# A change to a kernel

A Trainium2 kernel in raw Bass. Each change is traced through the code before it is run; then its result is given, and at the end why.

## The inputs

From the reference program:

~~~python
D_MODEL = 2048
BATCH = 1
SEQ = 256
DEPTH = 4
CHUNK = 64
Q_BLOCK = 128
N_MIXERS = 3
N_A = (DEPTH + 2) // 3
N_B = (DEPTH + 1) // 3
N_C = DEPTH // 3
PLE_DIM = 256
ROPE_THETA = 10000.0
EPS = 1e-6
DA_HEAD_DIM = 128
DA_V_DIM = 2 * DA_HEAD_DIM
DA_HEADS = D_MODEL // DA_V_DIM
DA_WIDTH = DA_HEADS * DA_V_DIM
MLA_NOPE = 128
MLA_ROPE = 64
MLA_V = 128
MLA_HEADS = D_MODEL // MLA_V
MLA_Q_RANK = 512
MLA_KV_RANK = 512
MLA_WIDTH = MLA_HEADS * MLA_V
LRU_WIDTH = D_MODEL
LRU_BLOCKS = 8
LRU_BLOCK = LRU_WIDTH // LRU_BLOCKS
CONV_WIDTH = 4
LRU_C = 8.0
F32 = jnp.float32
DEPTH_2 = 2
N_A_LAYERS = DEPTH_2 // 2
N_B_LAYERS = DEPTH_2 - N_A_LAYERS
SSD_EXPAND = 2
SSD_D_INNER = SSD_EXPAND * D_MODEL
SSD_HEAD_DIM = 64
SSD_N_HEADS = SSD_D_INNER // SSD_HEAD_DIM
SSD_N_GROUPS = 8
SSD_HEADS_PER_GROUP = SSD_N_HEADS // SSD_N_GROUPS
SSD_D_STATE = 128
SSD_CONV_W = 4
SSD_CHUNK = 256
SSD_BC_DIM = SSD_N_GROUPS * SSD_D_STATE
SSD_CONV_DIM = SSD_D_INNER + 2 * SSD_BC_DIM
def setup_inputs(seed=0):
    out = dict(first_inputs(seed))
    for name, value in second_inputs(seed + 1).items():
        if name != "x":
            out[name + "_2"] = value
    return out
def setup_inputs(seed=0):
    import zlib
    import numpy as np
    out = dict(_drawn_inputs(seed))
    spreads = {}
    factors = {'a_lambda_k1': 5.25,
     'a_lambda_q2': 3.025,
     'b_cq_norm': 8.0,
     'b_ckv_norm': 8.0,
     'b_q_nope_norm': 8.0,
     'b_q_rope_norm': 8.0,
     'b_k_nope_norm': 8.0,
     'b_k_rope_norm': 8.0,
     'c_b_a': 41.33,
     'c_b_x': 8.0,
     'ple_norm': 3.669,
     'ada_b_2': 8.0,
     'ln_g_2': 3.936,
     'ln_b_2': 4.018,
     'a_conv_b_2': 8.0,
     'a_D_2': 64.0,
     'a_norm_g_2': 26.151}
    for name, (base, spread) in spreads.items():
        noise = np.random.default_rng([zlib.crc32(name.encode()), seed]).standard_normal(out[name].shape)
        drawn = base * np.exp(spread * noise) if base else spread * noise
        out[name] = __import__('jax').numpy.asarray(drawn.astype(out[name].dtype))
    for name, factor in factors.items():
        out[name] = (out[name] * factor).astype(out[name].dtype)
    return out
~~~

## The kernel

This version passes the check below. Parts that the changes do not touch are left out, as marked.

~~~python
from contextlib import ExitStack, contextmanager
import math
import numpy as np
import concourse.bass as bass
from concourse import mybir
F32 = mybir.dt.float32
F32R = mybir.dt.float32r
I32 = mybir.dt.int32
ALU = mybir.AluOpType
ACT = mybir.ActivationFunctionType
AX = mybir.AxisListType
MUL, ADD, SUB, MAX, MIN = ALU.mult, ALU.add, ALU.subtract, ALU.max, ALU.min
P = 128
SEQ = 256
# ... lines 15 to 23 left out
S_GROUPS = 8
# ... lines 25 to 36 left out
VEC = {}
# ... lines 38 to 42 left out
CONST_PARTS = [("avg_model", P), ("avg_512", P), ("ones", P), ("ident", P),
               ("avg_256", P), ("avg_128", P), ("avg_64", P), ("swap_128", P), ("swap_64", P), ("mask", 3 * P), ("causal", P), ("pick", 64),
               ("inv_128", 1), ("inv_64", 1), ("eps_6", 1), ("eps_5", 1), ("slopes", 24)]
CON = {}
_at = 0
for _name, _n in CONST_PARTS:
    CON[_name] = _at
    _at += _n
NCON = _at
# ... lines 52 to 99 left out
class Steps:
    def __init__(self, counts, who):
        self.k, self.i, self.per, self.bank = {}, None, {}, 0
        self.counts, self.who = counts, who
    def at(self, name, more=0):
        k = self.k.get(name, 0) + more
        n = self.per.get(name, 0)
        if self.i is None or n == 0:
            return max(k, 0)
        return self.i * n + k
    def next(self, name, n=1):
        self.k[name] = self.k.get(name, 0) + n
        return self.at(name)
# ... lines 113 to 134 left out
def _program(nc, ctx, t, counts):
    def sb(name, shape, dt=F32):
        return ctx.enter_context(nc.sbuf_tensor(name, shape, dt))
    def sem(name):
        return ctx.enter_context(nc.semaphore(name))
# ... lines 140 to 147 left out
    con = sb("con", [P, NCON])
# ... lines 149 to 160 left out
    def view(at, *shape):
        n = int(np.prod(shape))
        assert at + n <= scratch.shape[1], (at + n, scratch.shape)
        v = scratch[:, at:at + n]
        if len(shape) == 2:
            v = v.rearrange("p (a b) -> p a b", a=shape[0])
        if len(shape) == 3:
            v = v.rearrange("p (a b c) -> p a b c", a=shape[0], b=shape[1])
        return v
    G = [ctx.enter_context(nc.psum_tensor(f"g{n}", [P, 512], F32)) for n in range(2)]
    bN = ctx.enter_context(nc.psum_tensor("norm_bank", [P, 512], F32))
    bR = ctx.enter_context(nc.psum_tensor("rope_bank", [P, 512], F32))
    bT = ctx.enter_context(nc.psum_tensor("turn_bank", [P, 512], F32))
    bS = [ctx.enter_context(nc.psum_tensor(f"score_bank{n}", [P, 512], F32)) for n in range(2)]
    bO = ctx.enter_context(nc.psum_tensor("out_bank", [P, 512], F32))
    pos_in, tail_in, vec_in, con_in = sem("pos_in"), sem("tail_in"), sem("vec_in"), sem("con_in")
    h_in = [sem(f"h_in{n}") for n in range(4)]
    p_in = sem("p_in")
    landed = [sem(f"landed{n}") for n in range(RAW)]
    hi_ready, lo_ready = sem("hi_ready"), sem("lo_ready")
    half_used = sem("half_used")
    tile_done, tile_taken = sem("tile_done"), sem("tile_taken")
    x_hi, x_lo = sem("x_hi"), sem("x_lo")
    res_ready = sem("res_ready")
    squared, summed, out_summed = sem("squared"), sem("summed"), sem("out_summed")
    norm_summed, factor_ready = sem("norm_summed"), sem("factor_ready")
    rot_done, rot_read = sem("rot_done"), sem("rot_read")
    swapped = [sem("swapped0"), sem("swapped1")]
    scaled, cos_done, roped = sem("scaled"), sem("cos_done"), sem("roped")
    turn_done, turn_read = sem("turn_done"), sem("turn_read")
    scored, score_read, maxed, exped = sem("scored"), sem("score_read"), sem("maxed"), sem("exped")
    weighted, mixed, mixed_read, y_ready = sem("weighted"), sem("mixed"), sem("mixed_read"), sem("y_ready")
    clamped, sig_ready = sem("clamped"), sem("sig_ready")
    trig_in, trig_out = sem("trig_in"), sem("trig_out")
    lam_in, lam_sum, lam_exp, lam_ready = sem("lam_in"), sem("lam_sum"), sem("lam_exp"), sem("lam_ready")
    p_ready, p_hi_ready, proj_done = sem("p_ready"), sem("p_hi_ready"), sem("proj_done")
    sq_head = sem("sq_head")
    dve_step, act_step = sem("dve_step"), sem("act_step")
    act_passed, pool_passed = sem("act_passed"), sem("pool_passed")
    soft_in, soft_out = sem("soft_in"), sem("soft_out")
    gates_in, gates_out, chain_in, chain_out = sem("gates_in"), sem("gates_out"), sem("chain_in"), sem("chain_out")
    gated, conv_done = sem("gated"), sem("conv_done")
    split_hi, split_lo = sem("split_hi"), sem("split_lo")
    group_done, group_read = sem("group_done"), sem("group_read")
# ... lines 205 to 211 stand in the diff
    pool_step, scaled_h = sem("pool_step"), sem("scaled_h")
    ln_shift, ln_go, ln_sq, mod_x = sem("ln_shift"), sem("ln_go"), sem("ln_sq"), sem("mod_x")
    ln_square, ln_var, ln_z = sem("ln_square"), sem("ln_var"), sem("ln_z")
    d_in, scratch_free = sem("d_in"), sem("scratch_free")
    out_ready, stored = sem("out_ready"), sem("stored")
    def K(name, n=None, rows=P):
        a = CON[name]
        w = dict(CONST_PARTS)[name] if n is None else n
        return con[0:rows, a:a + w]
    def V(name, j=0):
        a = VEC[name]
        return vec[:, a + j:a + j + 1]
    at = 0
    qs = view(at, 3, SEQ); at += 3 * SEQ
    sqh = view(at, 2, SEQ); at += 2 * SEQ
    qn = view(at, 2, SEQ); at += 2 * SEQ
    qr = view(at, 4, SEQ); at += 4 * SEQ
    t2 = view(at, 2, SEQ); at += 2 * SEQ
    vs = view(at, 2, SEQ); at += 2 * SEQ
    vtok = view(at, 2, 256); at += 512
    gz = view(at, 2, SEQ); at += 2 * SEQ
    zc = view(at, 2, SEQ); at += 2 * SEQ
    sm = view(at, 2, 384); at += 768
    pt = sm[:, 1]
    yo = view(at, 512); at += 512
    zg = view(8 * SEQ, 2, SEQ)
    sg = view(10 * SEQ, 2, SEQ)
    p_raw = sq[:]
    proj_first = [[bR, bN, bS[0], bS[1]], [bS[0], bS[1], bR, bN], [bS[0], bS[1], bR, bN], [bR, bN, bS[0], bS[1]]]
# ... lines 241 to 246 left out
    bsk = view(7 * SEQ, 2, SEQ)
    b_pe = view(9 * SEQ, SEQ)
    b_t2 = view(10 * SEQ, SEQ)
    b_kpe = view(11 * SEQ, SEQ)
    bsq = view(12 * SEQ, 3, SEQ)
    b_yo = view(12 * SEQ, 512)
    b_sm = view(15 * SEQ, 2, 384)
    b_vtok = view(15 * SEQ + 768, 2, 2, P)
    b_gz = view(15 * SEQ + 1280, 2, SEQ)
    b_zc = view(15 * SEQ + 1792, 2, SEQ)
    b_rq, b_rkv = view(24 * SEQ, SEQ), view(25 * SEQ, SEQ)
    b_cs = view(0, 2, SEQ)
    b_csq = view(15 * SEQ, 8, SEQ)
    xc = view(0, DT, SEQ)
    xbp = rsn.rearrange("p a b -> p (a b)")[:, 0:528].rearrange("p (a b) -> p a b", a=2)
    rg = view(DT * SEQ, 4, SEQ)
    ig = view(20 * SEQ, 4, SEQ)
    c_gz, c_zc = view(24 * SEQ, 2, SEQ), [cos_b[:], sin_b[:]]
    soft = view(25 * SEQ, 3, DT)
    c_half = tiny[:, 20:21]
    group_banks = (bR, bT, bO, bN)
    def group_tile(n):
        return group_banks[n // 2][:, n % 2 * SEQ:(n % 2 + 1) * SEQ]
    s_dx = view(0, 4, SEQ)
    s_z = view(4 * SEQ, 4, SEQ)
    s_y = view(8 * SEQ, 4, SEQ)
    s_xdt = view(12 * SEQ, 2, 4, P)
    s_cb = view(16 * SEQ, 384)
    s_tok = view(16 * SEQ + 384, 4, P)
# ... lines 276 to 281 stand in the diff
    s_xv = [rstd[:], vec[:, 0:SEQ]]
    ln_c = view(0, DT, SEQ)
    ln_a, ln_b = vec[:, 0:DT], vec[:, DT:2 * DT]
    d_q, d_k, d_v = view(0, 3, SEQ), view(3 * SEQ, 3, SEQ), view(6 * SEQ, 3, SEQ)
    d_vtok = view(9 * SEQ, 3, 2, P)
    d_s = view(12 * SEQ, 3, 384)
    d_mat = view(12 * SEQ + 1152, 3, 384)
    d_gz, d_zc = cos_a, sin_a
    ple_acc = [view((2 + n) * SEQ, SEQ) for n in range(2)]
    s_acc = [cos_b[:], con[:, CON["avg_256"] + 768:CON["avg_256"] + 1024]]
    d_acc = [view((21 + n) * SEQ, SEQ) for n in range(2)]
    block = ctx.enter_context(nc.Block())
    @block.sync
    def _(sp):
        c = Steps(counts, "sp")
        small = CON["pick"]
        sp.dma_start(scratch[:, 0:SEQ].bitcast(I32), t["positions"].to_broadcast([P, SEQ])).then_inc(pos_in, 16)
        sp.dma_start(con[:, small:], t["consts"][:, small:]).then_inc(tail_in, 16)
        sp.dma_start(vec[:], t["vecs"]).then_inc(vec_in, 16)
        for n in range(4):
            sp.dma_start(h[:, 4 * n:4 * n + 4], t["x"][:, 4 * n:4 * n + 4]).then_inc(h_in[n], 16)
        swaps = list(SWAPS)
        def swap_until(body, step):
            while swaps and (swaps[0][0], 2) < (body, step):
                _, value, n = swaps.pop(0)
                sp.wait_ge(scaled, value)
                sp.dma_start(qr[0:64, n], qn[64:P, n % 2]).then_inc(swapped[n % 2], 16)
                sp.dma_start(qr[64:P, n], qn[0:64, n % 2]).then_inc(swapped[n % 2], 16)
        for n, (_, _, at) in enumerate(LOADS):
# ... lines 311 to 321 left out
            if n == 0:
                sp.dma_start(con[:, 0:small], t["consts"][:, 0:small]).then_inc(con_in, 16)
# ... lines 324 to 328 left out
    def _(pe):
# ... lines 330 to 336 left out
        def tile(w, blocks, hi, lo, ks, fresh=False, arriving=0):
            pe.wait_ge(tile_taken, c.at("tile", 0 if fresh else -1))
            g = G[c.bank][:, 0:SEQ]
            c.bank ^= 1
# ... lines 341 to 353 left out
        def norm(mats, srcs, need, value, bank=bN):
            pe.wait_ge(factor_ready, c.at("norm"))
            pe.wait_ge(need, value)
            for n, s in enumerate(srcs):
                last = pe.matmul(bank[:, 0:SEQ], mats, s, start=n == 0, stop=n == len(srcs) - 1)
# ... lines 359 to 367 left out
        def model_norm(bank=bN):
            norm(K("avg_model"), [acc[:]], summed, c.next("sum", DT), bank)
        def rotate(buf, swap, n=1):
            pe.wait_ge(rot_read, c.at("rot"))
            pe.wait_ge(scaled, c.next("scaled", n))
            pe.matmul(bR[:, 0:SEQ], swap, buf, start=True, stop=True).then_inc(rot_done, 1)
# ... lines 374 to 384 left out
        def two_square_tiles(hi, lo):
            ws = [slot(), slot()]
            pe.wait_ge(tile_taken, c.at("tile"))
            for n in range(SLOT):
# ... lines 389 to 391 left out
                for e, w in enumerate(ws):
                    g = G[c.bank ^ e][:, 0:SEQ]
# ... lines 394 to 402 left out
        def mod_columns(accs, fresh=False):
# ... lines 404 to 407 left out
            for e in range(2):
                last = pe.matmul(G[c.bank][:, SEQ + e:SEQ + e + 1], a[:, e * P:(e + 1) * P], K("ones", 1), start=True, stop=True)
# ... lines 410 to 413 left out
        def begin_tile():
            c.next("tile")
            pe.wait_ge(tile_taken, c.at("tile", -2))
            g = G[c.bank][:, 0:SEQ]
            c.bank ^= 1
            return g
        def part(begun, hi, lo, first, last, at=0, length=SLOT):
# ... lines 421 to 433 left out
        def proj_half(layer, half, w, tiles, s):
            for n in tiles:
# ... lines 436 to 484 left out
        def a_norm_out():
            pe.wait_ge(turn_read, c.at("turn"))
            pe.wait_ge(out_summed, c.next("out_summed"))
            pe.matmul(bT[:, 0:SEQ], K("avg_256"), yo[:, 0:SEQ], start=True, stop=True).then_inc(norm_summed, 1)
            c.next("norm")
        def a_head(hi, lo, prev, first):
            for j in range(8):
# ... lines 492 to 496 left out
                if c.k["slot"] == 2:
                    pe.wait_ge(lam_in, 1)
                    pe.matmul(bS[0][:, 0:4], K("ones"), tiny[:, 0:4], start=True, stop=True).then_inc(lam_sum, 1)
# ... lines 500 to 509 left out
                if j == 7:
# ... lines 511 to 513 left out
                    for s in range(2):
                        q, k = qr[:, s], qr[:, 2 + s]
                        pe.matmul(bS[s][:, 0:P], q[:, 0:P], k[:, 0:P], start=True, stop=True)
                        pe.matmul(bS[s][:, P:3 * P], q[:, P:SEQ], k, start=True, stop=True).then_inc(scored, 1)
# ... lines 518 to 546 left out
        def b_pair(hi, lo, prev, columns=False):
            c.bank = 0
# ... lines 549 to 571 left out
            for s in range(2):
                r = slice(64 * s, 64 * s + 64)
                for u, v, w_ in ((0, P, P), (P, 3 * P, SEQ)):
                    q = slice(u, u + P)
                    pe.matmul(bS[s][:, u:v], bq[:, s, q], bk[:, s, 0:w_], start=True, stop=False)
                    last = pe.matmul(bS[s][:, u:v], b_pe[r, q], b_kpe[r, 0:w_], start=False, stop=True)
                last.then_inc(scored, 1)
            c.next("score_read", 2)
        def b_turn_weights():
            turn([b_sm[:, 0, n * P:(n + 1) * P] for n in range(3)], weighted, c.next("weighted"))
            pe.wait_ge(rot_read, c.at("rot"))
            for n in range(3):
                last = pe.transpose(bR[:, n * P:(n + 1) * P], b_sm[:, 1, n * P:(n + 1) * P], K("ident"))
# ... lines 585 to 629 left out
        def c_group(g):
            w = slot()
            pe.wait_ge(split_lo, g + 1)
            if g:
                pe.wait_ge(group_read, 8 * g)
            else:
                pe.wait_ge(factor_ready, c.at("norm"))
            for n in range(8):
                if n == 4:
                    second_half()
                for e in range(2):
                    k = 4 * (g % 2) + 2 * (n // 4) + e
                    wh, wl = [a[w][:, (2 * n + e) * P:(2 * n + e + 1) * P] for a in (w_hi, w_lo)]
                    pe.matmul(group_tile(n), wh, c_hi[:, k], start=e == 0, stop=False)
                    pe.matmul(group_tile(n), wh, c_lo[:, k], start=False, stop=False)
                    last = pe.matmul(group_tile(n), wl, c_hi[:, k], start=False, stop=e == 1)
                if n == 3:
                    last.then_inc(half_used, 1)
            last.then_inc(group_done, 1)
        def layer_c(layer, x, y):
            for s, (kind, n) in enumerate(C_ORDER):
                if kind == "group":
                    c_group(n)
                else:
                    square_tiles(*x, arriving=DT if s == 0 else 0)
                if s == 0:
                    model_norm()
            pe.wait_ge(p_ready, c.next("p"))
# ... lines 658 to 670 stand in the diff
            pe.wait_ge(s_y_ready, c.at("yd", -1))
            e = s_e[m % 2]
            for hh in range(2):
                r = slice(64 * hh, 64 * hh + 64)
                o = bO[r, 0:SEQ]
                pe.matmul(o, s_xdt[:, 0, m, r], e[:, hh, 0:SEQ], start=True, stop=False)
                last = pe.matmul(o[:, P:SEQ], s_xdt[:, 1, m, r], e[:, hh, SEQ:384], start=False, stop=True)
            last.then_inc(yd_done, 1)
# ... lines 679 to 686 stand in the diff
            norm(K("avg_512"), [acc[:]], s_sum, c.next("s_sum", 4))
        def s_turn_steps():
            turn([s_dt[:, 0:P], s_dt[:, P:SEQ], s_ac[:, 0:P], s_ac[:, P:SEQ]], dt_ready, 1)
        def s_group(g):
            turned = c.at("turn")
            for n in range(10):
                square_tiles(p_hi, p_lo)
                if g == 0 and n == 3:
                    s_turn_steps()
                if n == 0 and g in (3, 5):
                    mod_columns(s_acc)
                if g:
                    s_previous(g - 1, n, turned)
                if 4 <= n <= 7:
                    x = s_xv[n % 2]
                    turn([x[:, 0:P], x[:, P:SEQ]], gluon, c.next("gluon", 3 if n == 4 else 1))
                if n == 7:
                    pe.wait_ge(cb_read, c.at("cb"))
                    b, q = s_bc
# ... lines 706 to 713 stand in the diff
            turned = c.at("turn")
            for s in range(8):
                w = slot()
                for e in range(2):
                    tile(w, range(8 * e, 8 * e + 8), q_hi, q_lo, range(8 * (i % 2), 8 * (i % 2) + 8))
                if tail:
                    s_previous(S_GROUPS - 1, s, turned)
                if s == 4 and i < 2:
                    mod_columns(s_acc)
        def norm_tile(n):
            if n == 0:
                pe.wait_ge(factor_ready, c.at("norm"))
            pe.wait_ge(ln_sq, c.next("ln"))
            if n >= 4:
                pe.matmul(bR[:, 0:SEQ], K("avg_model"), h[:, n], start=n == 4, stop=n == DT - 1)
            last = pe.matmul(bN[:, 0:SEQ], K("avg_model"), ln_c[:, n], start=n == 0, stop=n == DT - 1)
            if n == DT - 1:
                last.then_inc(norm_summed, 1)
                c.next("norm")
        def norm_project(hi, lo, first, begun=0):
            for n in range(begun, DT):
                if n % 2 == 0:
                    w = slot()
                tile(w, range(n % 2 * 8, n % 2 * 8 + 8), hi, lo, range(first, first + 8))
                if 2 <= n < 6:
                    pe.wait_ge(tile_taken, c.at("tile", -2))
                    last = pe.matmul(bS[0][:, 0:SEQ], K("avg_512"), h[:, n - 2], start=n == 2, stop=n == 5)
                    if n == 5:
# ... lines 742 to 747 left out
        def layer_s():
            square_tiles(p_hi, p_lo, arriving=DT)
            for g in range(S_GROUPS):
# ... lines 751 to 753 left out
            s_project(S_PAIRS - 2, tail=True)
            pe.wait_ge(x_lo, c.next("x", 2))
            norm_project(q_hi, q_lo, 8 * ((S_PAIRS - 1) % 2))
        def d_scores(g):
            pe.wait_ge(tile_taken, c.at("tile", -1))
            pe.wait_ge(score_read, c.at("score_read"))
            b = (bS[0], bS[1], bR)[g]
# ... lines 761 to 770 left out
        def d_mix():
            pe.wait_ge(turn_read, c.at("turn"))
            pe.wait_ge(y_ready, c.at("mixed", S_GROUPS))
# ... lines 774 to 778 left out
        def d_turn_more_weights(g):
            for n in range(3):
                last = pe.transpose(bR[:, n * P:(n + 1) * P], d_s[:, g, n * P:(n + 1) * P], K("ident"))
# ... lines 782 to 834 left out
            elif layer == 1:
                layer_b(layer, x, y)
            else:
                layer_c(layer, x, y)
        layer_s()
        layer_d()
    @block.scalar
    def _(act):
        c = Steps(counts, "act")
        def link(ins):
            ins.then_inc(act_step, 1)
            act.wait_ge(act_step, c.next("act"))
        def hold(sem_, value):
            act.wait_ge(sem_, value)
            act.sem_inc(act_passed, 1)
        def trigonometry(sin, half):
            act.preload_act_table(ACT.Sin)
            act.wait_ge(trig_in, c.next("trig"))
            link(act.activation(half[:], sin[:], ACT.Sin, scale=0.5))
            act.activation(sin[:], sin[:], ACT.Sin).then_inc(trig_out, 1)
            act.preload_act_table_set("natural_log_exp_and_others")
        def hi_ahead(half, ahead=2):
            k = c.k["slot"] + ahead - 1
            cols = slice(half * HALF, (half + 1) * HALF)
            if half == 0:
                act.wait_ge(landed[MAIN_AT[k] % RAW], (MAIN_AT[k] // RAW + 1) * 16)
            act.activation(w_hi[k % SPLIT][:, cols], raw[MAIN_AT[k] % RAW][:, cols], ACT.Copy).then_inc(hi_ready, 1)
        def factor_pair():
            act.wait_ge(factor_ready, c.at("norm"))
# ... lines 864 to 876 stand in the diff
                act.wait_ge(tile_taken, c.at("tile"))
        def tail(n, hi, gain, sem_, value, par):
            hold(sem_, value)
            act.activation(hi[:, n], h[:, n], ACT.Copy, scale=gain).then_inc(x_hi, 1)
            hold(summed, c.at("sum", -1))
            act.activation(sq[:, par], h[:, n], ACT.Square).then_inc(squared, 1)
            c.next("sum")
        def factor(dst, eps="eps_6", bank=bN):
            act.wait_ge(factor_ready, c.at("norm"))
            act.wait_ge(norm_summed, c.next("norm"))
            link(act.activation(bank[:, SEQ:], bank[:, 0:SEQ], ACT.Ln, bias=K(eps)))
            act.activation(dst, bank[:, SEQ:], ACT.Exp, scale=-0.5).then_inc(factor_ready, 1)
        def factor_out():
            factor(rsn[:, 2], bank=bT)
        def sigmoid(buf, sem_, value):
            act.wait_ge(sem_, value)
            link(act.activation(buf, buf, ACT.Exp, scale=-1.0))
            link(act.activation(buf, buf, ACT.Ln, bias=1.0))
            act.activation(buf, buf, ACT.Exp, scale=-1.0).then_inc(sig_ready, 1)
            c.next("sig")
        def p_slot():
            c.next("slot")
            act.wait_ge(half_used, c.next("half"))
            hi_ahead(0)
            act.wait_ge(proj_done, c.next("proj"))
            hi_ahead(1)
        def gates(hi, gain_at, last):
            if last:
                act.wait_ge(mod_done, DT)
            for half in range(2):
                if half:
                    p_slot()
                def finish(j):
                    n = 8 * half + j
                    if last:
                        hold(res_ready, c.next("res"))
                        act.activation(hi[:, n], h[:, n], ACT.Identity, bias=mod[:, n:n + 1],
                                       scale=mod[:, DT + n:DT + n + 1]).then_inc(x_hi, 1)
                    else:
                        tail(n, hi, vec[:, gain_at + n:gain_at + n + 1], res_ready, c.next("res"), j % 2)
# ... lines 917 to 926 left out
        def out_and_gates(layer, x, y):
            a = VEC["ple_norm"] + layer * DT
            act.wait_ge(p_ready, c.at("p"))
            for i in range(0, 4):
                for j in range(4):
                    n = i * 4 + j
                    if n < DT - 1:
                        tick()
                        tail(n, x[0], vec[:, a + n:a + n + 1], tile_taken, c.at("tile"), j % 2)
            c.next("slot")
            tail(DT - 1, x[0], vec[:, a + DT - 1:a + DT], tile_taken, c.next("tile"), 1)
# ... lines 938 to 940 left out
            factor(rstd[:], bank=bT)
# ... lines 942 to 951 left out
        def a_softmax():
            act.wait_ge(maxed, c.next("maxed"))
            for s in range(2):
                act.activation(sm[:, s, 0:P], sm[:, s, 0:P], ACT.Exp, bias=tiny[:, 4 + 2 * s:5 + 2 * s],
                               accum_out=tiny[:, 8 + 2 * s:9 + 2 * s])
                last = act.activation(sm[:, s, P:384], sm[:, s, P:384], ACT.Exp, bias=tiny[:, 5 + 2 * s:6 + 2 * s],
                                      accum_out=tiny[:, 9 + 2 * s:10 + 2 * s])
            last.then_inc(exped, 1)
        def a_head(y, i, prev, first):
            for j in range(8):
                tick(read=True)
# ... lines 963 to 966 left out
                if c.k["slot"] == 3:
                    act.wait_ge(lam_sum, 1)
                    act.activation(tiny[:, 4:8], bS[0][:, 0:4], ACT.Exp).then_inc(lam_exp, 1)
# ... lines 970 to 1002 left out
        def b_turned():
            turned(b_sm[:, 0], bT[:, 0:384])
            turned(b_sm[:, 1], bR[:, 0:384])
        def b_pair(y, i, prev, p_of=None):
            tick(3, read=True)
# ... lines 1008 to 1021 left out
            tick()
# ... lines 1023 to 1027 left out
            tick()
# ... lines 1029 to 1032 left out
            for s in range(2):
                act.activation(b_sm[:, s, 0:P], b_sm[:, s, 0:P], ACT.Exp, bias=tiny[:, 4 + 2 * s:5 + 2 * s],
                               accum_out=tiny[:, 8 + 2 * s:9 + 2 * s])
                last = act.activation(b_sm[:, s, P:384], b_sm[:, s, P:384], ACT.Exp, bias=tiny[:, 5 + 2 * s:6 + 2 * s],
                                      accum_out=tiny[:, 9 + 2 * s:10 + 2 * s])
            last.then_inc(exped, 1)
        def layer_b(layer, x, y):
            for n in range(9):
# ... lines 1041 to 1043 left out
                tick(read=True)
                if n < 8:
                    name = "b_cq_norm" if n < 4 else "b_ckv_norm"
                    act.activation(c_hi[:, n], b_cs[:, n % 2], ACT.Copy, scale=V(name, n % 4)).then_inc(x_hi, 1)
# ... lines 1048 to 1067 left out
        def softplus(e, u, w, l):
            act.wait_ge(soft_in, c.next("soft"))
            act.activation(e, u, ACT.Exp, scale=-1.0).then_inc(soft_out, 1)
            act.wait_ge(soft_in, c.next("soft"))
            link(act.activation(l, u, ACT.Ln))
            act.activation(w, l, ACT.Exp, scale=-1.0).then_inc(soft_out, 1)
# ... lines 1074 to 1076 left out
        def c_sigmoid(buf, read):
            act.wait_ge(group_read, read)
            b = buf.rearrange("p a b -> p (a b)")
            link(act.activation(b, b, ACT.Exp, scale=-1.0))
            link(act.activation(b, b, ACT.Ln, bias=1.0))
            act.activation(b, b, ACT.Exp, scale=-1.0).then_inc(gates_out, 1)
        def c_decay():
# ... lines 1084 to 1086 left out
            act.activation(bS[0][:], u[:, 0:512], ACT.Tanh)
            link(act.activation(bS[1][:], u[:, 512:1024], ACT.Tanh))
            link(act.activation(u, u, ACT.Exp, scale=-1.0))
            act.preload_act_table_set("natural_log_exp_and_others")
        def c_scale():
            for f, a in ((ACT.Ln, {}), (ACT.Exp, dict(scale=-1.0)), (ACT.Ln, dict(scale=0.5, bias=c_half))):
                act.activation(bS[0][:], bS[0][:], f, **a)
                link(act.activation(bS[1][:], bS[1][:], f, **a))
            act.activation(bS[0][:], bS[0][:], ACT.Exp, scale=-0.5)
            act.activation(bS[1][:], bS[1][:], ACT.Exp, scale=-0.5).then_inc(chain_out, 1)
# ... lines 1097 to 1104 left out
                act.wait_ge(half_used, c.next("half"))
                hi_ahead(0)
                for g in range(4):
                    if s == C_AT[g] - 2:
                        c_split(g)
                if kind == "group":
                    act.wait_ge(group_done, n + 1)
                else:
                    act.wait_ge(tile_done, c.next("tile"))
                hi_ahead(1)
                for g in range(4):
                    if s == C_AT[g] + 1:
                        c_sigmoid(rg, 8 * g + 4)
                    if s == C_AT[g] + 2:
                        c_sigmoid(ig, 8 * g + 8)
                    if s == C_AT[g] + 3:
                        c_decay()
                    if s == C_AT[g] + 4:
                        c_scale()
                if kind == "z":
                    sigmoid(c_zc[n % 2], clamped, c.next("clamped"))
                    if n:
                        y_high(n - 1)
                    if n == 12:
                        split_p(layer)
            y_high(DT - 1)
            p_slot()
            out_and_gates(layer, x, y)
# ... lines 1133 to 1149 stand in the diff
            at = 4 * (g % 4)
            act.activation(q_hi[:, at:at + 4], s_y, ACT.Copy).then_inc(x_hi, 1)
        def s_sigmoid(n):
            sigmoid(s_zc[n % 2], clamped, c.next("clamped"))
        def s_square(m):
            act.wait_ge(s_y_ready, c.next("s_y"))
            act.wait_ge(s_sum, c.at("s_y", -2))
            act.activation(rsn[:, m % 2], s_y[:, m], ACT.Square).then_inc(s_sq, 1)
        def scale_h(q, which):
            act.wait_ge(mod_x, which)
            last = act.activation(h[:, 4 * q:4 * q + 4], h[:, 4 * q:4 * q + 4], ACT.Copy, scale=DEEPNORM_ALPHA)
            if q == 3:
# ... lines 1162 to 1168 stand in the diff
                factor(rsn[:, 2], "eps_5")
            if step == 6:
# ... lines 1171 to 1191 stand in the diff
            def squares(n):
                for m in LN_TILES[n]:
                    act.wait_ge(ln_go, c.next("ln_go"))
                    act.activation(ln_c[:, m], h[:, m], ACT.Square).then_inc(ln_sq, 1)
            for s in range(8):
                c.next("slot")
                act.wait_ge(tile_done, c.next("tile"))
                hi_ahead(0)
                squares(2 * s)
                act.wait_ge(tile_done, c.next("tile"))
                hi_ahead(1)
                squares(2 * s + 1)
            act.wait_ge(norm_summed, c.next("norm"))
            act.activation(rsn[:, 0], bR[:, 0:SEQ], ACT.Square).then_inc(ln_square, 1)
            act.wait_ge(ln_var, w + 1)
            link(act.activation(rsn[:, 1], rsn[:, 1], ACT.Ln, bias=K("eps_5")))
            act.activation(rstd[:], rsn[:, 1], ACT.Exp, scale=-0.5).then_inc(factor_ready, 1)
        def affine(dst, z, scale, bias):
            return act.activation(dst, z, ACT.Identity, scale=scale, bias=bias)
        def layer_s():
            tick()
            act.activation(tiny[:, 0:1], V("s_A_log"), ACT.Exp).then_inc(soft_out, 1)
            s_softplus_begin()
            for g in range(S_GROUPS):
                s_group(g)
                if g in (2, 4):
                    s_project()
            s_project(tail=True)
            norm_project(0)
        def s_softplus_begin():
            act.wait_ge(soft_in, c.next("soft"))
            act.activation(s_y[:, 0], s_y[:, 1], ACT.Exp, scale=-1.0).then_inc(soft_out, 1)
        def s_softplus_end():
            act.wait_ge(soft_in, c.next("soft"))
            link(act.activation(s_y[:, 3], s_y[:, 1], ACT.Ln))
            act.activation(s_y[:, 2], s_y[:, 3], ACT.Exp, scale=-1.0).then_inc(soft_out, 1)
        def d_softmax():
            act.wait_ge(maxed, c.next("maxed"))
            act.activation(d_s[:, :, 0:P], d_s[:, :, 0:P], ACT.Exp, bias=tiny[:, 4:5], scale=P ** -0.5,
                           accum_out=tiny[:, 8:9])
            act.activation(d_s[:, :, P:384], d_s[:, :, P:384], ACT.Exp, bias=tiny[:, 5:6], scale=P ** -0.5,
# ... lines 1233 to 1240 left out
        def d_norm_tiles(n):
            for m in range(D_NORM_TILES[n], D_NORM_TILES[n + 1]):
                gain, bias = V("ln_g", m), V("ln_b", m)
                last = affine(p_hi[:, m], h[:, m], gain, bias)
                if m % 2 == 0:
                    last = affine(h[:, m], h[:, m], gain, bias)
                last.then_inc(x_hi, 1)
        def d_head(i, par, prev):
            for n in range(10):
# ... lines 1250 to 1257 left out
                else:
                    tick()
# ... lines 1260 to 1273 left out
                if kind == 8:
                    d_weights(0)
                    if not prev:
                        turned(d_s[:, 1], bR[:, 0:384])
# ... lines 1278 to 1281 left out
        def layer_d():
            c.next("turn", 1 + 4 * S_GROUPS)
# ... lines 1284 to 1304 left out
        for n in range(DT):
            tail(n, p_hi, V("norm_gain", n), h_in[n // 4], 16, n % 2)
# ... lines 1307 to 1312 left out
        link(act.activation(c_silu, c_silu, ACT.Exp, scale=-1.0))
        link(act.activation(c_silu, c_silu, ACT.Ln, bias=1.0))
        act.activation(c_silu, c_silu, ACT.Exp, scale=-1.0).then_inc(ada_z, 1)
# ... lines 1316 to 1327 left out
    def _(dve):
        c = Steps(counts, "dve")
        def link(ins):
            ins.then_inc(dve_step, 1)
            dve.wait_ge(dve_step, c.next("dve"))
        def lo_half(half, ahead=2):
            k = c.k["slot"] + ahead - 1
            cols = slice(half * HALF, (half + 1) * HALF)
# ... lines 1336 to 1366 left out
        def take(columns=False):
# ... lines 1368 to 1371 left out
            g = G[c.bank][:, 0:SEQ]
            if columns:
                add = vec[:, VEC["ada_b"] + 2 * q:VEC["ada_b"] + 2 * q + 2]
                dve.tensor_tensor(mod[:, 2 * q:2 * q + 2], G[c.bank][:, SEQ:SEQ + 2], add, ADD).then_inc(mod_done, 1)
            c.bank ^= 1
# ... lines 1377 to 1394 left out
        def tail(n, x, gain):
# ... lines 1396 to 1403 left out
        def gates(layer, x, gain_at, last):
            for half in range(2):
# ... lines 1406 to 1414 left out
                def low(j):
# ... lines 1416 to 1421 left out
                    else:
                        tail(n, x, vec[:, gain_at + n:gain_at + n + 1])
# ... lines 1424 to 1432 left out
        def out_and_gates(layer, x, y):
            a = VEC["ple_norm"] + layer * DT
            for i in range(0, 4):
                for j in range(4):
# ... lines 1437 to 1446 left out
                    tail(n, x, vec[:, a + n:a + n + 1])
# ... lines 1448 to 1482 left out
        def a_head(y, i, prev, first, jl):
            for j in range(8):
# ... lines 1485 to 1523 left out
                if j == 7:
                    a_silu(0)
                    for s in range(2):
                        dve.wait_ge(scored, c.next("scored"))
                        dve.scalar_tensor_tensor(sm[:, s], bS[s][:, 0:384], P ** -0.5, K("mask"), MUL, ADD).then_inc(score_read, 1)
# ... lines 1529 to 1551 left out
        def rope(dst, sin, other):
            dve.wait_ge(rot_done, c.next("rot"))
            dve.tensor_tensor(dst, bR[:, 0:SEQ], sin, MUL).then_inc(rot_read, 1)
# ... lines 1555 to 1569 left out
        def b_pair(y, i, prev, p_of=None):
            c.bank = 0
# ... lines 1572 to 1613 left out
            for s in range(2):
                dve.wait_ge(scored, c.next("scored"))
                dve.scalar_tensor_tensor(b_sm[:, s], bS[s][:, 0:384], 192 ** -0.5, K("mask"), MUL, ADD).then_inc(score_read, 1)
# ... lines 1617 to 1675 left out
        def c_split(g):
            dve.wait_ge(split_hi, g + 1)
            k = slice(4 * (g % 2), 4 * (g % 2) + 4)
            dve.tensor_tensor(c_lo[:, k], xc[:, 4 * g:4 * g + 4], c_hi[:, k], SUB).then_inc(split_lo, 1)
        def c_gates(g):
            dve.wait_ge(group_done, g + 1)
            for n in (0, 1, 4, 5, 2, 3, 6, 7):
                m = 2 * (n // 4) + n % 2
                bias = V("c_b_x" if n % 4 > 1 else "c_b_a", 4 * g + m)
                dst = (ig if n % 4 > 1 else rg)[:, m]
                dve.tensor_scalar(dst, group_tile(n), bias, SIG_MIN, ADD, MAX).then_inc(group_read, 1)
# ... lines 1687 to 1694 left out
        def c_scale():
            b = ig.rearrange("p a b -> p (a b)")
            dve.wait_ge(chain_out, c.next("chain"))
            for e in range(2):
                last = dve.tensor_tensor(b[:, 512 * e:512 * e + 512], b[:, 512 * e:512 * e + 512], bS[e][:], MUL)
# ... lines 1700 to 1785 left out
        def s_y_out(g, m):
            dve.wait_ge(yd_done, c.next("yd"))
# ... lines 1788 to 1790 left out
        def s_inputs(g, m):
# ... lines 1792 to 1795 left out
            for b in range(2):
                for hh in range(2):
                    head = 8 * g + 2 * m + hh
                    last = dve.tensor_scalar(s_xdt[:, b, m, 64 * hh:64 * hh + 64], bT[:, b * P + 64 * hh:b * P + 64 * hh + 64],
                                             s_tok[:, b, head:head + 1], None, MUL)
# ... lines 1801 to 1807 left out
        def s_y_lo(g):
            dve.wait_ge(x_hi, c.next("x"))
            four = slice(4 * (g % 4), 4 * (g % 4) + 4)
            dve.tensor_tensor(q_lo[:, four], s_y, q_hi[:, four], SUB).then_inc(x_lo, 1)
        def s_previous(g, step):
            if step < 4:
                s_y_out(g, step)
            if step == 6:
                s_scale_y(g)
        def s_steps(n):
            if n == 0:
                softplus_sum(s_y[:, 0], s_y[:, 1])
            if n == 1:
# ... lines 1821 to 1823 left out
                dve.tensor_tensor_scan(s_ac[:], s_y[:, 1], s_y[:, 0], 0.0, MUL, ADD).then_inc(dt_ready, 1)
            if n == 4:
                dve.wait_ge(turn_done, c.next("turn"))
                dve.tensor_copy(s_tok.rearrange("p a b -> p (a b)"), bT[:]).then_inc(turn_read, 1)
                dve.wait_ge(turn_read, c.at("turn"))
        def s_group(g):
            for n in range(10):
# ... lines 1831 to 1847 left out
                if n == 7:
                    dve.wait_ge(cb_done, c.next("cb"))
                    dve.tensor_tensor(s_cb[:, 0:P], bS[0][:, 0:P], K("causal"), MUL)
                    dve.tensor_copy(s_cb[:, P:SEQ], bS[0][:, P:SEQ])
                    dve.tensor_tensor(s_cb[:, SEQ:384], bS[0][:, SEQ:384], K("causal"), MUL).then_inc(cb_read, 1)
# ... lines 1853 to 1856 left out
        def s_project(i, tail=False):
            dve.wait_ge(scaled_h, 1)
            for s in range(8):
                if tail and s == 7:
                    s_y_lo(S_GROUPS - 1)
# ... lines 1862 to 1870 left out
                if tail:
                    s_previous(S_GROUPS - 1, s)
        def norm_shift(n):
# ... lines 1874 to 1876 left out
            for m in LN_TILES[n]:
                dve.tensor_tensor(h[:, m], h[:, m], bS[0][:, 0:SEQ], SUB).then_inc(ln_go, 1)
        def layer_norm(w):
# ... lines 1880 to 1882 left out
            link(dve.tensor_tensor(rsn[:, 2], bR[:, 0:SEQ], rstd[:], MUL))
# ... lines 1884 to 1894 left out
        def layer_s():
# ... lines 1896 to 1906 left out
            for g in range(S_GROUPS):
# ... lines 1908 to 1910 left out
            s_project(S_PAIRS - 2, tail=True)
            scale, gain = mod[:, 64:80], vec[:, VEC["ln_g"]:VEC["ln_g"] + DT]
            dve.tensor_tensor(ln_a, gain, scale, MUL)
            link(dve.tensor_tensor(ln_b, vec[:, VEC["ln_b"]:VEC["ln_b"] + DT], scale, MUL))
# ... lines 1915 to 1917 left out
        def d_finish_scores(g, i, par):
            b = (bS[0], bS[1], bR)[g]
            dve.wait_ge(scored, c.next("scored"))
            dve.scalar_tensor_tensor(d_s[:, g], d_mat[:, g], con[:, bass.ds(i * 2 + (CON["slopes"] + 8 * g + par), 1)],
# ... lines 1922 to 2008 left out
        for n in range(DT):
            tail(n, (p_hi, p_lo), V("norm_gain", n))
# ... lines 2011 to 2030 left out
    def _(pool):
# ... lines 2032 to 2118 left out
            c.next("turn", 2)
            out_and_gates(layer)
        def layer_c(layer):
            c.next("norm")
            for kind, n in C_ORDER:
                if kind != "group":
                    c.next("tile")
                if kind == "z":
                    clamp(c_zc[n % 2], c_gz[:, n % 2])
            out_and_gates(layer)
        def s_silu(n):
            buf = s_bc[n] if n < 2 else s_xv[n % 2] if n < 6 else s_z[:, n - 6]
            pool.wait_ge(sig_ready, c.next("sig"))
            pool.tensor_tensor(buf, buf, s_zc[n % 2], MUL).then_inc(gluon, 1)
            c.next("gluon")
        def s_weights(m):
            e = s_e[m % 2]
            pool.wait_ge(decayed, c.next("decayed"))
            pool.wait_ge(cb_read, c.at("cb"))
            pool.tensor_tensor(e[:, 0], e[:, 0], s_cb, MUL)
            pool.tensor_tensor(e[:, 1], e[:, 1], s_cb, MUL).then_inc(m_ready, 1)
        def s_add_square(m):
            pool.wait_ge(s_sq, c.next("s_sq"))
            pool.wait_ge(s_sum, c.at("s_sq", -1))
            if m == 0:
                pool.wait_ge(norm_summed, c.at("norm"))
                pool.sem_inc(pool_passed, 1)
                pool.tensor_copy(acc[:], rsn[:, 0]).then_inc(s_sum, 1)
                c.next("norm")
# ... lines 2148 to 2155 stand in the diff
            for n in range(10):
                if n:
                    s_silu(n - 1)
                if g:
                    s_previous(n)
                if n == 8:
                    c.next("cb")
                if n > 7:
                    s_weights(n - 8)
            s_silu(9)
        def layer_s():
            for g in range(S_GROUPS):
                s_group(g)
            for step in range(4):
                s_previous(step)
            c.next("tile", 1 + 10 * S_GROUPS + DT * S_PAIRS)
            c.next("norm")
        def layer_d():
            pool.wait_ge(norm_summed, c.at("norm"))
            pool.dma_start(d_mat.rearrange("p a b -> p (a b)"), t["distance"]).then_inc(d_in, 16)
            def head(gate_at=10):
                c.next("tile", gate_at)
                s_gate()
                c.next("tile", 10 - gate_at)
            def s_gate():
                pool.wait_ge(tile_taken, c.at("tile"))
                pool.wait_ge(gluon, c.at("gluon"))
                pool.sem_inc(pool_passed, 1)
                pool.tensor_scalar(d_zc[:], d_gz[:], SIG_MIN, None, MAX).then_inc(clamped, 1)
# ... lines 2185 to 2187 left out
            head(4)
            for _ in range(1, DIL_HEADS):
                head()
# ... lines 2191 to 2290 left out
def _constants():
    f = {"avg_model": np.full((P, P), 1 / D), "avg_512": np.full((P, P), 1 / 512),
         "avg_256": np.full((P, P), 1 / 256), "avg_128": np.full((P, P), 1 / 128),
# ... lines 2294 to 2308 left out
    f["pick"] = np.concatenate([np.eye(64), np.eye(64, k=-1)])
# ... lines 2310 to 2322 left out
COUNTS = {
# ... lines 2324 to 2329 left out
    ('pe', 's_pairs'): {'tile': 36, 'slot': 28, 'norm': 2, 'turn': 8, 'x': 2, 'gluon': 20, 'cb': 2, 'rows': 8, 'yd': 8, 's_sum': 8},
# ... lines 2331 to 2339 left out
    ('act', 's_pairs'): {'tile': 36, 'y': 2, 'half': 20, 'act': 42, 'clamped': 20, 'slot': 28, 'norm': 2, 'sig': 20, 'rows': 8, 's_y': 8},
# ... lines 2341 to 2349 left out
    ('dve', 's_pairs'): {'tile': 36, 'y': 2, 'dve': 64, 'x': 2, 'slot': 28, 'norm': 2, 'turn': 8, 'glued': 20, 'gluon': 20, 'cb': 2, 'rows': 8, 'yd': 8},
# ... lines 2351 to 2356 left out
    ('pool', 's_pairs'): {'norm': 2, 'sig': 20, 'gluon': 20, 'cb': 2, 'rows': 8, 'decayed': 8, 's_sq': 8},
    ('pool', 'd_heads'): {'tile': 10, 'gluon': 1, 'sig': 1},
}
def kernel(**inputs):
# ... lines 2361 to 2371 left out
    t = {n: nc.dram_tensor(f"in_{n}", a.shape, mybir.dt.from_np(a.dtype), kind="ExternalInput").ap()
         for n, a in arrays.items()}
    t["out"] = nc.dram_tensor("out_h", (P, DT, SEQ), F32, kind="ExternalOutput").ap()
# ... lines 2375 to 2378 left out
~~~

## The check

Each version is built for the chip and then run in the instruction-level simulator with its race detector on. The run must end, and the outputs must be finite and agree with the reference within bounds. A version can fail by a data race, a semaphore race, a deadlock, NaN or inf, wrong values, a read of memory that it has not written, or a refusal by the build. The simulator fills memory that was never written with NaN and refuses most reads of bytes that still belong to an earlier tile. The race detector takes semaphore waits and drains, with what follows from them, as order. Queue order serves between TensorE's matmuls and transposes, except in the row-tile case below; on another engine it does not order a compute instruction's write after an earlier compute instruction's read, whatever the distance. It also counts as data races, when nothing orders them, two engines on one PSUM bank and 32-partition quadrant, reads included; two matmuls from different row tiles of one tiling mode into one bank and quadrant; and two Pool instructions in which different Q7 cores both read or both write the same 16 partitions, the cores being counted from each operand's start partition. A wait on an engine's compute instruction covers its earlier compute instructions. Most reads of SBUF or PSUM bytes last written under another tensor's name are refused, padding included.

## Change 1, to the kernel above

~~~diff
--- before.py
+++ after.py
@@ -205,7 +205,8 @@
     ada_in, ada_z = sem("ada_in"), sem("ada_z")
     ada_used, ada_done, mod_done = sem("ada_used"), sem("ada_done"), sem("mod_done")
     swap_in, dt_ready, conved = sem("swap_in"), sem("dt_ready"), sem("conved")
-    rows_done, rows_read, decayed = sem("rows_done"), sem("rows_read"), sem("decayed")
+    rows_out, decayed = sem("rows_out"), sem("decayed")
+    rows_in = [sem("rows_in0"), sem("rows_in1")]
     m_ready, yd_done, s_y_ready, s_sq = sem("m_ready"), sem("yd_done"), sem("s_y_ready"), sem("s_sq")
     s_sum, cb_done, cb_read, gluon = sem("s_sum"), sem("cb_done"), sem("cb_read"), sem("gluon")
     xdt_done, y_scaled = sem("xdt_done"), sem("y_scaled")
@@ -276,6 +277,8 @@
     s_xbp = view(18 * SEQ + 384, 2, 264)
     s_e = [view(20 * SEQ + 400, 2, 384),
            con[:, CON["avg_256"]:CON["avg_256"] + 768].rearrange("p (a b) -> p a b", a=2)]
+    s_flat = [view(20 * SEQ + 400, 768), con[:, CON["avg_256"]:CON["avg_256"] + 768]]
+    s_rows = nc.dram_tensor("s_rows", (1, 64 * 384), F32, kind="Internal").ap()
     s_zc = [view(23 * SEQ + 400, SEQ), sin_b[:]]
     s_ac, s_dt = cos_a, sin_a
     s_bc = [sq[:, 0], sq[:, 1]]
@@ -658,13 +661,6 @@
             w, s = slot(), c.k["slot"]
             proj_half(layer, 0, w, range(8), s)
             out_and_gates(layer, y, x, 0)
-        def s_rows(g, m):
-            pe.wait_ge(dt_ready, 1)
-            pe.wait_ge(rows_read, c.next("rows") - 1)
-            for hh, bank in ((0, bR), (1, bS[1])):
-                r, at = slice(64 * hh, 64 * hh + 64), CON["pick"] + 8 * g + 2 * m
-                last = pe.matmul(bank[:, 0:SEQ], con[r, at:at + 1].to_broadcast([64, P]), s_ac[r], start=True, stop=True)
-            last.then_inc(rows_done, 1)
         def s_out(m, turned):
             pe.wait_ge(m_ready, c.next("yd"))
             pe.wait_ge(turn_read, turned)
@@ -679,8 +675,6 @@
         def s_previous(g, step, turned):
             if step < 4:
                 s_out(step, turned)
-            if step < 2:
-                s_rows(g, step + 2)
             if step == 5:
                 s_norm()
         def s_norm():
@@ -706,8 +700,6 @@
                     pe.matmul(bS[0][:, 0:SEQ], b[:, 0:P], q, start=True, stop=True)
                     pe.matmul(bS[0][:, SEQ:384], b[:, P:SEQ], q[:, P:SEQ], start=True, stop=True).then_inc(cb_done, 1)
                     c.next("cb")
-                if n > 7:
-                    s_rows(g, n - 8)
             c.next("gluon", 4)
         def s_project(i, tail=False):
             pe.wait_ge(x_lo, c.next("x", 2))
@@ -864,13 +856,15 @@
             act.wait_ge(norm_summed, c.next("norm"))
             link(act.activation(bN[:], bN[:], ACT.Ln, bias=K("eps_6")))
             act.activation(rsn.rearrange("p a b -> p (a b)")[:, 0:512], bN[:], ACT.Exp, scale=-0.5).then_inc(factor_ready, 1)
-        def tick(tiles=1, read=False):
+        def tick(tiles=1, read=False, decay=None):
             c.next("slot")
             if tiles == 1:
                 act.wait_ge(half_used, c.next("half"))
             else:
                 act.wait_ge(tile_done, c.at("tile", (tiles + 1) // 2))
             hi_ahead(0)
+            if decay:
+                s_decay(*decay)
             act.wait_ge(tile_done, c.next("tile", tiles))
             hi_ahead(1)
             if read:
@@ -1133,17 +1127,26 @@
         def split_p(layer):
             act.wait_ge(p_in, 16 * (c.next("p")))
             act.activation(c_hi[:, 0:2], p_raw, ACT.Copy).then_inc(p_hi_ready, 1)
+        def s_rows_out():
+            act.wait_ge(dt_ready, 1)
+            lines = s_rows.rearrange("a (h t) -> (a h) t", h=64)
+            act.dma_start(lines[:, 0:SEQ], s_ac[0:64]).then_inc(rows_out, 16)
+            act.dma_start(lines[:, SEQ:384], s_ac[0:64, P:SEQ]).then_inc(rows_out, 16)
+        def s_fetch(g, m):
+            pair = 4 * g + m
+            if pair == 0:
+                act.wait_ge(rows_out, 32)
+            if pair > 1:
+                act.wait_ge(yd_done, pair - 1)
+            act.dma_start(s_flat[m % 2], s_rows[:, 768 * pair:768 * pair + 768].to_broadcast([P, 768])).then_inc(rows_in[m % 2], 16)
         def s_decay(g, m):
-            act.wait_ge(rows_done, c.next("rows"))
-            act.wait_ge(yd_done, max(4 * g + m - 1, 0))
+            act.wait_ge(rows_in[m % 2], 16 * (2 * g + m // 2 + 1))
             for hh in range(2):
-                bank = (bR, bS[1])[hh]
                 for b in range(2):
                     head = 8 * g + 2 * m + hh
-                    last = act.activation(s_e[m % 2][:, hh, SEQ * b:SEQ + P * b], bank[:, P * b:SEQ], ACT.Relu,
-                                          scale=-1.0, bias=s_tok[:, 2 + b, head:head + 1])
-            last.then_inc(rows_read, 1)
-            act.wait_ge(rows_read, c.at("rows"))
+                    e = s_e[m % 2][:, hh, SEQ * b:SEQ + P * b]
+                    last = act.activation(e, e, ACT.Relu, scale=-1.0, bias=s_tok[:, 2 + b, head:head + 1])
+            link(last)
             act.activation(s_e[m % 2], s_e[m % 2], ACT.Exp, scale=-1.0).then_inc(decayed, 1)
         def s_y_hi(g):
             act.wait_ge(y_ready, c.next("y"))
@@ -1162,7 +1165,7 @@
                 last.then_inc(scaled_h, 1)
         def s_previous(g, step):
             if step < 2:
-                s_decay(g, step + 2)
+                s_fetch(g, step + 2)
             if step < 4:
                 s_square(step)
             if step == 5:
@@ -1171,21 +1174,24 @@
                 s_y_hi(g)
         def s_group(g):
             for n in range(10):
-                tick()
+                tick(decay=(g - 1, n + 1) if g and n in (1, 2) else (g, n - 8) if n > 7 else None)
                 if g == 0 and n == 0:
                     s_softplus_end()
+                if g == 0 and n == 2:
+                    s_rows_out()
                 if g == 0 and 2 <= n <= 5:
                     scale_h(n - 2, 1)
                 if n:
                     s_sigmoid(n - 1)
                 if g:
                     s_previous(g - 1, n)
-                if n > 7:
-                    s_decay(g, n - 8)
+                if n == 7:
+                    s_fetch(g, 0)
+                    s_fetch(g, 1)
             s_sigmoid(9)
         def s_project(tail=False):
             for s in range(8):
-                tick(2)
+                tick(2, decay=(S_GROUPS - 1, s + 1) if tail and s in (1, 2) else None)
                 if tail:
                     s_previous(S_GROUPS - 1, s)
         def norm_project(w):
@@ -2148,8 +2154,8 @@
             else:
                 pool.tensor_tensor(acc[:], acc[:], rsn[:, m % 2], ADD).then_inc(s_sum, 1)
         def s_previous(step):
-            if step < 2:
-                s_weights(step + 2)
+            if step in (1, 2):
+                s_weights(step + 1)
             if step < 4:
                 s_add_square(step)
         def s_group(g):
~~~

### Trace

1. The hunks, in order.
 - Semaphores: `rows_done` and `rows_read` go; `rows_out` and `rows_in[0..1]` come, a net gain of one.
 - `s_flat` gives 2-D views of the two `s_e` slots (scratch 5520..6288, and con from `avg_256` for 768); `s_rows` is an Internal DRAM tensor of 64*384 words.
 - PE: `s_rows(g, m)` and its two calls go, freeing bR and bS[1].
 - ACT `tick` takes `decay`. New `s_rows_out` and `s_fetch`; `s_decay` now works in place on `s_e`.
 - ACT `s_previous`, `s_group` and `s_project` are rescheduled.
 - Pool: `s_weights(2)` and `s_weights(3)` move from steps 0, 1 to steps 1, 2.

2. Same values? In the old form, `pick` is `np.eye(64)` over `np.eye(64, k=-1)`. Column 8g+2m therefore selects row 8g+2m of `s_ac[0:64]`, and in the lower half row 64+8g+2m+1. The new form sends only `s_ac[0:64]` out, so it relies on the lower half repeating the same 64 heads. `s_tok[:, 2 + b, head:head + 1]` is indexed with both parities of head below 64, and its transposes cover all 128 rows, so heads 0..63 stand in rows 0..63, odd ones included. Line h of `s_rows` holds t 0..255, then t 128..255. Pair 4g+m starts at 768*pair, which is head 8g+2m, with head+1 at 384. The old slices `bank[:, P * b:SEQ]` went to columns 0:256 and 256:384; the layout is identical. Values agree.

3. Are all DRAM words written before reading? Columns 0:256 and 256:384 of all 64 lines are written. `s_fetch` at pair 0 waits `rows_out` 32, which is both DMAs in full. The Trainium skill's DMA page says that only the full count means landed, and 32 is the full count of both. Later fetches issue on ACT after that wait. Closed.

4. Is `s_ac` ready at `s_rows_out`? It waits `dt_ready` 1, incremented by the `tensor_tensor_scan` in DVE `s_steps(1)`. That needs `softplus` results, which ACT issues in `s_softplus_end` at n=0, two steps before n=2. DVE step 1 can need ACT work of n≤1 only, as far as the printed lines go; PE needs `dt_ready` itself at n=3. No cycle. `cos_a` is next written in the last layer as `d_gz`, long after ACT saw 32.

5. Operand legality. A DMA from ACT is HWDGE with F32 on both sides, so no cast. The destination has 128 partitions in dim 0; the source is a partition broadcast like `t["positions"].to_broadcast([P, SEQ])`. The rearrangement `"a (h t) -> (a h) t"` has a=1, and 64*384 matches. In the activations, source and destination are the same SBUF slice, with a [P,1] bias. `decay=(0, 0)` is a nonempty tuple, hence true. Legal.

6. `rows_in` counts. Slot 0 receives (0,0), (0,2), (1,0), ...; the wait is 16*(2g+m//2+1): (0,0)→16, (0,2)→32, (3,2)→128, (7,2)→256. Slot 1 matches with m=1, 3. Can two DMAs on one semaphore be in flight? Fetch (g,2) issues at step 0 of the next group, after `s_decay(g, 0)` waited in tick 8. Fetch (g+1,0) issues at n=7, after `s_decay(g, 2)` in tick 1. Never two.

7. Overwriting `s_e`. Pair p waits `yd_done` p-1, that is, PE finished pair p-2, the slot's former user. Pair 2: 1; pair 17: 16; pair 31: 30. The Exp of p-2 precedes Pool's multiply through `decayed`, and that precedes PE through `m_ready`. So the former pair's ACT, Pool and PE accesses of the slot are all before the DMA. Pairs 0 and 1 have no `yd_done` wait. The former contents there are con's matrices and mask and layer A's `sm`/`yo`, read in earlier layers; ACT at g=0, n=7 has passed `tile_done` of this layer, whose inputs depend on those readers. Closed on the printed chain.

8. Relu before Exp in place. `link(last)` waits for the fourth Relu, and a wait covers earlier ones on the engine. The link count and increment both grow by one. `COUNTS` still says `'act': 42` and `'rows': 8` for `s_pairs`; do those break? The printed `layer_s` of ACT and Pool unrolls `for g in range(S_GROUPS)` with no `s_pairs` loop, so that row is not used there. Closed.

9. `s_tok` read by ACT without `rows_done`. DVE's copy increments `turn_read` at n=4 of group 0. PE's later turns need bT free again, so PE has waited for it by the turns at n=5 to 7, if `turn` waits for `turn_read` as `a_norm_out` does; its body is left out. DVE's own order also places the copy before the `take` of later tiles: PE needs `tile_taken` for tile 7 or earlier before the matmuls whose `half_used` ACT waits for in tick 8. Either way the read is ordered.

10. Deadlock over the shift, group g≥1.
 - n=0: ACT fetches pair (g-1,2) after `yd_done` of (g-1,0). PE's `s_out(0)` needs `s_weights(0)`, fed by tick 8 of the former group.
 - n=1: tick 1 decays m=2, then step 1 fetches m=3 after `s_out(1)`, fed by tick 9.
 - Pool at n=1 does `s_silu(0)`, then `s_weights(2)`; `s_silu(0)` needs ACT's `s_sigmoid(0)` at n=1, after tile 1. PE's `s_out(2)` comes after tile 2.
 - n=2: tick 2 decays m=3; Pool `s_silu(1)`, `s_weights(3)`; PE `s_out(3)` after tile 3.

 Each of these waits points to the same or a lower step. Does DVE's clamp for `s_sigmoid(1)` stand behind `s_y_out(2)` or later? Behind (2) is harmless, since `s_out(2)` needs only `s_silu(0)`. A clamp a whole step later would close a cycle. DVE's clamp lines are left out.

11. Does ACT's wait inside `tick` starve PE? `hi_ahead(0)` is issued first, and `hi_ahead` fills slots ahead of PE's current one. The decay waits only for a DMA already issued. Not a cycle.

12. Tail. `tick(2, decay=(7, s + 1))` at s=1, 2 gives m=2, 3; fetches are at s=0, 1 with `yd_done` 29 and 30. Pool's four steps perform weights 2, 3 at steps 1, 2, and PE's `s_out(2)` comes at s=2. `s_square(2)` needs `s_sum` of m=0, from Pool step 0, ahead of the moved weights. Fine.

13. Removed waits. PE loses `rows_read`; the banks it protected, bR and bS[1], have no other printed use inside the groups. `norm_tile` next writes bR at n≥4, after `factor_ready`; ACT reads of the rows no longer exist. `dt_ready` remains waited for in `s_turn_steps`. For ACT, `rows_done` guarded the bank reads, now gone, and the `s_tok` read of step 9; `s_e` is covered by `rows_in` and `yd_done`. No orphan count: Pool and DVE show no use of the removed names in printed lines.

14. Forecast: no fault found. The riskiest new access is the fetch DMA over `s_e[m % 2]`, closed by `act.wait_ge(yd_done, pair - 1)`. The remaining doubt is DVE's unseen clamp placement and the first-use order of the slots. A pass is expected.

Verdict before the run: it passes the check (chance of passing: 82 in 100).

### Result

The version passed the check. It also gave the right result on a Trainium2 chip.

## Why change 1 passed

A near version failed with a semaphore race:

~~~text
SemaphoreRace: Activation (I-36353) waits for semaphore $180 rows_in >= 16, which can be met by Activation (I-36347) (incremented it to 16) and also by Activation (I-36348) (incremented it to 32): on hardware the wait may pass after either.
~~~

From that version to this one:

~~~diff
--- before.py
+++ after.py
@@ -206,5 +206,6 @@
     ada_used, ada_done, mod_done = sem("ada_used"), sem("ada_done"), sem("mod_done")
     swap_in, dt_ready, conved = sem("swap_in"), sem("dt_ready"), sem("conved")
-    rows_out, rows_in, decayed = sem("rows_out"), sem("rows_in"), sem("decayed")
+    rows_out, decayed = sem("rows_out"), sem("decayed")
+    rows_in = [sem("rows_in0"), sem("rows_in1")]
     m_ready, yd_done, s_y_ready, s_sq = sem("m_ready"), sem("yd_done"), sem("s_y_ready"), sem("s_sq")
     s_sum, cb_done, cb_read, gluon = sem("s_sum"), sem("cb_done"), sem("cb_read"), sem("gluon")
@@ -1138,7 +1139,7 @@
             if pair > 1:
                 act.wait_ge(yd_done, pair - 1)
-            act.dma_start(s_flat[m % 2], s_rows[:, 768 * pair:768 * pair + 768].to_broadcast([P, 768])).then_inc(rows_in, 16)
+            act.dma_start(s_flat[m % 2], s_rows[:, 768 * pair:768 * pair + 768].to_broadcast([P, 768])).then_inc(rows_in[m % 2], 16)
         def s_decay(g, m):
-            act.wait_ge(rows_in, 16 * (4 * g + m + 1))
+            act.wait_ge(rows_in[m % 2], 16 * (2 * g + m // 2 + 1))
             for hh in range(2):
                 for b in range(2):
~~~

The easiest place to break is the pair of fetches issued back to back at `if n == 7:`, namely `s_fetch(g, 0)` and `s_fetch(g, 1)`. Both DMAs can be in flight when `s_decay(g, 0)` waits. The line that keeps this right is `.then_inc(rows_in[m % 2], 16)`, matched by `act.wait_ge(rows_in[m % 2], 16 * (2 * g + m // 2 + 1))`.

Each semaphore then has at most one DMA in flight. The fetch for (g,2) follows the wait for (g,0) in the tick at n=8. The fetch for the next group's m=0 at n=7 follows the wait for (g,2) in the tick at n=1.

The near version used one `rows_in` and waited `16 * (4 * g + m + 1)`. The message says `rows_in >= 16` can be met by I-36347 or by I-36348. These are likely the fetches of pairs 0 and 1, and I-36353 the wait of `s_decay(0, 0)`. Program order of the two DMAs does not decide which completes first.

The deciding rule is in the message and also on the Trainium skill's DMA page, which asks for one semaphore per in-flight slot. Slot reuse is kept by `act.wait_ge(yd_done, pair - 1)`.

The trace in hindsight. The forecast was right. Step 6 decided it: it listed both semaphores' users and showed never two DMAs in flight on one. Its values recount: (0,0) 16, (0,2) 32, (3,2) 128, (7,2) 256. Step 14 named the overwrite closed by `yd_done` as the riskiest access; the near run puts the most exposed place at the completion count, which step 6 had closed.

Steps 9 and 10 rested on left-out lines (the body of `turn`, the DVE's clamps), and step 7 on earlier layers' readers for pairs 0 and 1. The pass settles these for the simulator's check: no race on `s_tok` or the first fetches, and no deadlock. The chip run gave the right result too.

To carry over. When a change prefetches by DMA into two buffers, check that no semaphore has two of those DMAs in flight when an intermediate count is waited for. List each buffer's issue and wait in program order, across the group boundary as well.
